# A change to a kernel

A Trainium2 kernel in Tile. Each change is traced through the code before it is run; then its result is given, and at the end why.

## The inputs

From the reference program:

~~~python
D_MODEL = 1024
BATCH = 1
SEQ = 1024
DEPTH = 1
HEAD_DIM = 64
MIX_WIDTH = D_MODEL
SB_WIDTH = MIX_WIDTH // 2
SB_HEADS = SB_WIDTH // HEAD_DIM
DF_V_DIM = 2 * HEAD_DIM
DF_WIDTH = MIX_WIDTH - SB_WIDTH
DF_HEADS = DF_WIDTH // DF_V_DIM
DF_QK_WIDTH = DF_HEADS * 2 * HEAD_DIM
IN_PROJ_WIDTH = 3 * SB_WIDTH + 2 * DF_QK_WIDTH + DF_WIDTH
SCALE = HEAD_DIM ** -0.5
Q_BLOCK = 128
ALIBI_SLOPES = tuple(2.0 ** (-8.0 * (h + 1) / DF_HEADS) for h in range(DF_HEADS))
N_GROUPS = 4
EXPERTS_PER_GROUP = 4
N_EXPERTS = N_GROUPS * EXPERTS_PER_GROUP
TOP_K_IN_GROUP = 2
D_EXPERT = D_MODEL // 2
PLE_DIM = 256
NORM_EPS = 1e-6
kernel_name = 'hymba_stickbreak_diffattn_hmoe_ple'
_drawn_inputs = setup_inputs
def setup_inputs(seed: int = 0) -> dict:
    key = jax.random.key(seed)
    ks = jax.random.split(key, 23)
    f32 = jnp.float32
    def nrm(k, shape, scale):
        return jax.random.normal(k, shape, f32) * scale
    def gain(k, shape):
        return 1.0 + 0.02 * jax.random.normal(k, shape, f32)
    return {
        'x': nrm(ks[0], (BATCH, SEQ, D_MODEL), 1.0),
        'p': nrm(ks[1], (DEPTH, BATCH, SEQ, PLE_DIM), 1.0),
        'g_mix': gain(ks[2], (DEPTH, D_MODEL)),
        'w_in': nrm(ks[3], (DEPTH, D_MODEL, IN_PROJ_WIDTH), D_MODEL ** -0.5),
        'lambda_q1': nrm(ks[4], (DEPTH, HEAD_DIM), 0.1),
        'lambda_k1': nrm(ks[5], (DEPTH, HEAD_DIM), 0.1),
        'lambda_q2': nrm(ks[6], (DEPTH, HEAD_DIM), 0.1),
        'lambda_k2': nrm(ks[7], (DEPTH, HEAD_DIM), 0.1),
        'g_sb_out': gain(ks[8], (DEPTH, SB_WIDTH)),
        'g_df_out': gain(ks[9], (DEPTH, DF_V_DIM)),
        'w_out': nrm(ks[10], (DEPTH, MIX_WIDTH, D_MODEL), MIX_WIDTH ** -0.5),
        'g_ffn': gain(ks[11], (DEPTH, D_MODEL)),
        'w_router_group': nrm(ks[12], (DEPTH, D_MODEL, N_GROUPS), D_MODEL ** -0.5),
        'b_router_group': nrm(ks[13], (DEPTH, N_GROUPS), 0.01),
        'w_router_expert': nrm(ks[14], (DEPTH, D_MODEL, N_EXPERTS), D_MODEL ** -0.5),
        'b_router_expert': nrm(ks[15], (DEPTH, N_EXPERTS), 0.01),
        'w_expert_gate': nrm(ks[16], (DEPTH, N_EXPERTS, D_MODEL, D_EXPERT), D_MODEL ** -0.5),
        'w_expert_up': nrm(ks[17], (DEPTH, N_EXPERTS, D_MODEL, D_EXPERT), D_MODEL ** -0.5),
        'w_expert_down': nrm(ks[18], (DEPTH, N_EXPERTS, D_EXPERT, D_MODEL), D_EXPERT ** -0.5),
        'g_ple': gain(ks[19], (DEPTH, D_MODEL)),
        'w_ple_gate': nrm(ks[20], (DEPTH, D_MODEL, D_MODEL), D_MODEL ** -0.5),
        'w_ple_proj': nrm(ks[21], (DEPTH, PLE_DIM, D_MODEL), PLE_DIM ** -0.5),
        'g_final': gain(ks[22], (D_MODEL,)),
    }
def setup_inputs(seed=0):
    import zlib
    import numpy as np
    out = dict(_drawn_inputs(seed))
    spreads = {}
    factors = {'lambda_q2': 3.162,
     'g_sb_out': 3.092,
     'g_df_out': 3.678,
     'g_ffn': 2.993,
     'b_router_group': 5.89,
     'b_router_expert': 8.0,
     'g_ple': 8.0,
     'g_final': 2.828}
    for name, (base, spread) in spreads.items():
        noise = np.random.default_rng([zlib.crc32(name.encode()), seed]).standard_normal(out[name].shape)
        drawn = base * np.exp(spread * noise) if base else spread * noise
        out[name] = __import__('jax').numpy.asarray(drawn.astype(out[name].dtype))
    for name, factor in factors.items():
        out[name] = (out[name] * factor).astype(out[name].dtype)
    return out
~~~

## The kernel

This version passes the check below. Parts that the changes do not touch are left out, as marked.

~~~python
LOG=[];IDLE=[]
import math
from contextlib import ExitStack
import concourse.bass as bass
import concourse.tile as tile
from concourse import mybir
FT = mybir.dt.float32
FR = mybir.dt.float32r
BF = mybir.dt.bfloat16
I32 = mybir.dt.int32
AF = mybir.ActivationFunctionType
OP = mybir.AluOpType
# ... lines 13 to 16 left out
S = 1024
NB = S // 128
# ... lines 19 to 28 left out
def bcast(ap, n):
    return bass.AP(tensor=ap.tensor, offset=ap.offset, ap=[[0, 128], [1, n]])
# ... lines 31 to 38 left out
def split(nc, hi, lo, src, eng=None):
    nc.scalar.activation(hi, src, AF.Copy)
    (eng or nc.vector).tensor_tensor(lo, src, hi.bitcast(FT), OP.subtract)
# ... lines 42 to 88 left out
def rmsnorm_rows(nc, pool, out, x, g, junk, tag):
    ss = pool.tile([128, 1], FT, name="ss", tag=tag + "ss")
    nc.scalar.activation(junk, x, AF.Square, accum_out=ss)
# ... lines 92 to 106 left out
def lambdas(k):
# ... lines 108 to 110 left out
    for i, a in enumerate((k.lambda_q1, k.lambda_k1, k.lambda_q2, k.lambda_k2)):
# ... lines 112 to 125 left out
def square(k, pa, b, ss):
    junk = pa.tile([128, D], FT, name="junk", bufs=1)
    k.nc.scalar.activation(junk, k.xt[b], AF.Square, accum_out=ss)
# ... lines 129 to 145 left out
    raw = k.wp.tile([128, NC, 128], FT, name="wraw", bufs=2)
# ... lines 147 to 149 left out
    hi = k.wp.tile([128, NC, 128], FR, name="whi", bufs=2)
    k.last_hi = k.nc.scalar.activation(hi, raw, AF.Copy)
    return hi
def split_lo(k, raw, hi, eng=None):
    lo = k.wp.tile([128, NC, 128], BF, name="wlo", bufs=2)
    k.last_lo = (eng or k.nc.vector).tensor_tensor(lo, raw, hi.bitcast(FT), OP.subtract)
    return lo
def load_w(k, col, eng=None):
    raw = load_raw(k, col)
    hi = split_hi(k, raw)
    return hi, split_lo(k, raw, hi, eng)
def group_items(k, W, spans, evac):
    nc = k.nc
    items = []
    for s0, s1 in spans:
# ... lines 165 to 167 left out
        def mm(c0, s0=s0, s1=s1, half=half, o=o, n=n, st=st):
# ... lines 169 to 178 left out
            if c0 == NC - 2:
                with k.tc.high_priority(offset=k.boost):
                    evac(s0, s1, ps)
        items += [(n / 512 * 1.3, lambda c0=c0, mm=mm: mm(c0)) for c0 in range(0, NC, 2)]
    return items
HALVES = ((0, 512), (512, 1024))
QUARTERS = ((0, 256), (256, 512), (512, 768), (768, 1024))
ROWS2 = ((0, 64), (64, 128))
def evac_k(k, P):
    nc = k.nc
    def f(s0, s1, ps):
        s = slice(s0, s1)
        for i, (a, b) in enumerate(ROWS2):
            oa, ob = ROWS2[1 - i]
            nc.scalar.activation(P.K[i][a:b, s], ps[a:b], AF.Copy)
            nc.vector.tensor_tensor(P.K[i][oa:ob, s], ps[a:b], P.K[i][a:b, s].bitcast(FT), OP.subtract)
    return f
def evac_q(k, P, scale):
    nc = k.nc
    def f(s0, s1, ps):
        s = slice(s0, s1)
        for i, (a, b) in enumerate(ROWS2):
# ... lines 201 to 207 left out
def evac_v(k, P):
    nc = k.nc
    def f(s0, s1, ps):
# ... lines 211 to 215 left out
        def turn():
            for j in range(n):
                nc.tensor.transpose(pt[:, j, :], vt[:, j * 128:(j + 1) * 128], k.ident)
            with k.tc.high_priority(offset=k.boost):
                if P.df:
                    split(nc, P.V[0][:, b0:b0 + n, :], P.V[1][:, b0:b0 + n, :], pt[:, :n])
                else:
                    p4 = pt.rearrange("p j (h d) -> p j h d", h=2)
                    for h in range(2):
                        split(nc, P.V[h][:, b0:b0 + n, 0:64], P.V[h][:, b0:b0 + n, 64:128], p4[:, :n, h, :])
        P.turns.append(turn)
    return f
def pair(k, p):
    P = Ctx()
    P.df, h = divmod(p, 4)
    P.h = h
    P.ch = 4 * P.df + h
    P.slope = 2.0 ** (-2.0 * (h + 1))
    if P.df:
        P.cols = (2048 + h * 128, 1536 + h * 128, 2560 + h * 128)
        P.qscale = 0.125 / P.slope
    else:
        P.cols = (512 + h * 128, h * 128, 1024 + h * 128)
        P.qscale = 0.125
    P.W = {}
    P.turns = []
    return P
PAIR_TILES = [f"{n}{i}" for n in ("K", "Qh", "Ql", "V") for i in range(2)]
def alloc_pair(k, P, pool):
    P.K = [pool.tile([128, S], FR, name=f"K{i}") for i in range(2)]
    P.Qh = [pool.tile([128, S], FR, name=f"Qh{i}") for i in range(2)]
    P.Ql = [pool.tile([128, S], FR, name=f"Ql{i}") for i in range(2)]
    P.V = [pool.tile([128, NB, 128], FR, name=f"V{i}") for i in range(2)]
def weights_item(k, P, i, eng=None):
    def f():
        P.W[i] = load_w(k, P.cols[i], eng)
    return (0.0, f)
def value_projection(k, P):
    g = group_items(k, lambda: P.W[2], HALVES, evac_v(k, P))
    turn = (0.45, lambda: P.turns.pop(0)())
    return g[:4] + [turn], g[4:] + [turn]
def key_query_projection(k, P):
    items = group_items(k, lambda: P.W[0], HALVES, evac_k(k, P))
    items.append(weights_item(k, P, 2))
    return items + group_items(k, lambda: P.W[1], HALVES, evac_q(k, P, P.qscale))
# ... lines 261 to 265 left out
def bank_z(k, df=True):
    k.nz += df
    third = df and k.nz % 3 == 0
    return k.pz.tile([128, 512], FT, name="zx" if third else "z", bufs=1 if third else 2)
def scores(k, P, c, i, c0, c1, mask):
    nc = k.nc
    z = bank_z(k, P.df)
# ... lines 273 to 275 left out
    nc.tensor.matmul(z[:, :wm], P.Qh[c][:, q], P.K[c][:, c0:c0 + wm], start=True, stop=False)
    nc.tensor.matmul(z[:, :wm], P.Ql[c][:, q], P.K[c][:, c0:c0 + wm], start=False, stop=not mask)
# ... lines 278 to 280 left out
def turn_rows(k, pr, rows, g, W):
# ... lines 282 to 285 left out
    for jj in range(2):
        j = 2 * g + jj
        for ii in range(2):
            if j <= 2 * pr + ii:
                nc.tensor.transpose(ps[:, jj, ii, :], rows[ii][:, j * 128:(j + 1) * 128], k.ident)
    with k.tc.high_priority(offset=k.boost):
        if g < pr:
            split(k.nc, hi, lo, ps)
        else:
            nc.gpsimd.memset(hi[:, 1, 0, :].bitcast(FT), 0.0)
            nc.gpsimd.memset(lo[:, 1, 0, :].bitcast(FT), 0.0)
            split(nc, hi[:, 0], lo[:, 0], ps[:, 0])
            split(nc, hi[:, 1, 1, :], lo[:, 1, 1, :], ps[:, 1, 1, :])
    W[g] = hi, lo
def sb_row_items(k, P, h, i, out):
    nc = k.nc
    n = (i + 1) * 128
    items = []
    st = {}
    ch = chunks_of(n)
    for c0, c1 in reversed(ch):
# ... lines 307 to 319 left out
        items.append(((c1 - c0) / 512 * 0.43, f))
    return items
def df_row_items(k, P, i, out):
    nc = k.nc
    n = (i + 1) * 128
    ch = chunks_of(n)
    items = []
    es, rs = [], []
    off = (NB - 1 - i) * 128
    for c in range(2):
        st = {}
        for x, (c0, c1) in enumerate(ch):
            def f(c=c, x=x, c0=c0, c1=c1, st=st):
# ... lines 333 to 340 left out
                if x < len(ch) - 1:
                    return
                if len(ch) == 2:
# ... lines 344 to 351 left out
                es.append(row)
                rs.append(r)
                if c == 0:
                    nc.scalar.activation(row[:, :n], row[:, :n], AF.Copy, scale=r)
                else:
                    nc.vector.scalar_tensor_tensor(es[0][:, :n], row[:, :n], r, es[0][:, :n],
                                                   op0=OP.mult, op1=OP.add)
                    out.append(es[0])
            items.append(((c1 - c0) / 512 * 0.43, f))
    return items
def units_of(k, P):
    units, OT = [], {}
    for pr in range(NB // 2):
        for h in range(1 if P.df else 2):
            u = Ctx()
            u.P, u.pr, u.h, u.rows, u.score, u.W = P, pr, h, [], [], {}
            for ii in range(2):
                i = 2 * pr + ii
                u.score.append((i, df_row_items(k, P, i, u.rows) if P.df else sb_row_items(k, P, h, i, u.rows)))
            u.turn = lambda g, u=u: turn_rows(k, u.pr, u.rows, g, u.W)
            u.value = lambda g, u=u: value(k, u, g, OT)
            u.last = P.df or h == 1
            u.finish = lambda u=u: finish_o(k, OT[u.pr], u.P, u.pr)
            units.append(u)
    return units
def value(k, u, g, OT):
    nc, P, h, pr = k.nc, u.P, u.h, u.pr
    nj = 2 * pr + 2
    if g == 0:
        u.po = k.ppv.tile([128, 256], FT, name="pv", bufs=1)
    po = u.po
    hi, lo = u.W.pop(g)
    for jj in range(2):
        j = 2 * g + jj
        wh, wl = (t[:, jj].rearrange("p a b -> p (a b)") for t in (hi, lo))
        v0, v1 = (P.V[0][:, j, :], P.V[1][:, j, :]) if P.df else (P.V[h][:, j, :], None)
        first, last = j == 0, j == nj - 1
        nc.tensor.matmul(po, v0, wh, start=first, stop=False)
        nc.tensor.matmul(po, v0, wl, start=False, stop=last and not P.df)
        if P.df:
            nc.tensor.matmul(po, v1, wh, start=False, stop=last)
    if g < pr:
        return
    if h == 0:
        OT[pr] = k.wk.tile([128, 256], FT, name="ot", bufs=3)
    ot = OT[pr]
    with k.tc.high_priority(offset=k.boost):
        if P.df:
            nc.scalar.activation(ot, po, AF.Copy)
        else:
            (a, b), (oa, ob) = ROWS2[h], ROWS2[1 - h]
            t = k.wk.tile([128, 256], FT, name="ofold", bufs=2)
            nc.scalar.activation(t[a:b], po[oa:ob], AF.Copy)
            nc.vector.tensor_tensor(ot[a:b], po[a:b], t[a:b], OP.add)
def attend_items(k, P):
    units = units_of(k, P)
    flat = lambda u: [x for _, row in u.score for x in row]
    np = 6 if P.df else 4
    items = flat(units[0])
    late = None
    ends = {}
    for n, u in enumerate(units):
        nxt = flat(units[n + 1]) if n + 1 < len(units) else []
        if late is not None:
            nxt.insert(min(1, len(nxt)), late[0])
            if late[1] is not None:
                nxt.insert(min(3, len(nxt)), (0.11, late[1]))
                ends[units[n - 1].pr] = len(items) + len(nxt)
        items += nxt
        T = [(0.43, lambda g=g, u=u: u.turn(g)) for g in range(u.pr + 1)]
        V = [(np * 0.15, lambda g=g, u=u: u.value(g)) for g in range(u.pr + 1)]
        items.append(T[0])
        for g in range(u.pr):
            items += [T[g + 1], V[g]]
        if n == 0:
            ends["v"] = len(items)
        late = (V[u.pr], u.finish if u.last else None)
    items += [late[0], (0.11, late[1])]
    return items, ends
class Mix:
# ... lines 432 to 437 stand in the diff
        self.nT = self.nV = 0
        self.emit = lambda c, f: f()
# ... lines 440 to 446 stand in the diff
            u.p, u.ready, u.turns, u.vals, u.wready = p, [], 0, 0, {}
            for i, row in u.score:
                n = (i + 1) * 128
                for x, (c, f) in enumerate(row):
                    self.S.append((u, c, f, n, x % len(chunks_of(n)) == len(chunks_of(n)) - 1, x))
                    main += c
            for g in range(u.pr + 1):
                self.T.append((u, g))
                self.V.append((u, g))
                main += 0.44 + (0.7 if P.df else 0.47)
            if u.last:
                self.F.append(u)
        self.tot["m", p], self.tot["p", p] = main, sum(x[1] for x in proj)
        self.done["m", p] = self.done["p", p] = 0.0
        self.P += [(p, *x) for x in proj]
    def ready_s(self):
        u = self.S[0][0]
        if not u.allowed():
            return None
        return self.zfree[0 if u.P.df else 1]
    def do_s(self):
        u, c, f, n, last, x = self.S.pop(0)
        self.emit(c, f)
        self.pe += c + 0.03
        w = c / 0.43 * 512
        self.done["m", u.p] += c
        act = lambda m: 0.2 + m / 1400
        dve = lambda m: 0.12 + m / 960
        if u.P.df:
            a = self.on("dve", self.pe, dve(w))
            if last:
                d = self.on("dve", a, 0.2)
                e = self.on("act", d, act(n))
                d = self.on("dve", e, 0.15)
                if x < len(chunks_of(n)):
                    self.on("act", d, act(n))
                else:
                    u.ready.append(self.on("dve", d, dve(n)))
        else:
            a = self.on("act", self.pe, 2 * act(w))
            if last:
                u.ready.append(self.on("pool", self.on("dve", a, 0.12 + 2 * n / 960) + 0.1, 0.15 + 1.9 * n / 1000))
        self.zfree = self.zfree[1:] + [a + 0.1]
    def ready_t(self):
        u, g = self.T[0]
        if len(u.ready) < 2 or self.nT - self.nV >= self.wt:
            return None
        return max(max(u.ready) + 0.1, self.tpfree[0])
    def do_t(self):
        u, g = self.T.pop(0)
        self.emit(0.44, lambda: u.turn(g))
        u.turns += 1
        self.nT += 1
        self.pe += 0.44
        self.done["m", u.p] += 0.44
        a = self.on("act", self.pe, 0.6, True)
        d = self.on("dve", a, 0.7, True)
        u.wready[g] = d + 0.15
        self.tpfree = self.tpfree[1:] + [d]
    def ready_v(self):
        u, g = self.V[0]
        if g not in u.wready or not u.values(g):
            return None
        return max(u.wready[g], self.pvfree[0] if g == 0 else 0.0)
    def do_v(self):
        u, g = self.V.pop(0)
        c = 0.7 if u.P.df else 0.47
        self.emit(c, lambda: u.value(g))
        u.vals += 1
        self.nV += 1
        self.pe += c
        self.done["m", u.p] += c
        if g == u.pr:
            a = self.on("act", self.pe, 0.4, True)
            self.pvfree = [a if u.P.df else self.on("dve", a, 0.45, True)]
# ... lines 522 to 533 stand in the diff
            return None
        return self.mmfree[0] if kind == "first" else 0.0
    def do_p(self):
        p, kind, c, f, ok = self.P.pop(0)
        f()
        self.pe += c
# ... lines 540 to 545 stand in the diff
    def share(self, what, p):
        t = self.tot[what, p]
        return p + (self.done[what, p] / t if t else 1.0)
    def run(self, until=lambda: False):
        do = {"v": self.do_v, "t": self.do_t, "s": self.do_s, "f": self.do_f, "p": self.do_p}
        get = {"v": self.ready_v, "t": self.ready_t, "s": self.ready_s, "f": self.ready_f, "p": self.ready_p}
        left = lambda: {x: q for x, q in zip("vtsfp", (self.V, self.T, self.S, self.F, self.P)) if q}
        while left() and not until():
            ready = {x: get[x]() for x in left()}
            ready = {x: t for x, t in ready.items() if t is not None}
            now = [x for x in "vtsf" if x in ready and ready[x] <= self.pe + 0.02]
            pick = now[0] if now else None
            if "p" in ready and ready["p"] <= self.pe + 0.02:
                m = self.share("m", self.V[0][0].p) if self.V else 1e9
                kind = self.P[0][1]
                if pick is None or kind == "weights" or self.share("p", self.P[0][0]) < m:
                    pick = "p"
            if pick is None:
                pick = min(ready, key=ready.get)
                IDLE.append((self.pe,max(self.pe,ready[pick])-self.pe,pick,self.V[0][0].p if self.V else -1)); self.pe = max(self.pe, ready[pick])
            t0=self.pe
            who=(self.V[0][0].p if self.V else -1)
            do[pick]()
            LOG.append((pick,t0,self.pe,who,dict(self.at)))
def run_pairs(k, Ps, qk, n, last):
    mix = Mix(k, 3)
    us = [units_of(k, P) for P in Ps[:n + 1]]
    every = [u for x in us for u in x]
    state = {"kq": 0, "v": {}}
    def proj(items, p, ok=None, end=None):
        out = []
        per = NC // 2
        for x, (c, f) in enumerate(items):
            kind = "last" if c > 1 and x % (per + 1 if end is None else per) == per - 1 else "mid"
            out.append([kind, c * 1.05, f, ok if x == 0 else None])
        return out
    for p in range(n + 1):
        P, Q = Ps[p], Ps[min(p + 1, n)]
        v0, v1 = value_projection(k, P)
        def group(items, ok, then):
            out = []
            for x, (c, f) in enumerate(items):
                kind = "first" if x == 0 else "last" if x == 3 else "mid"
                if x == len(items) - 1:
                    g = f
                    f = lambda g=g: (g(), then())
                out.append((kind, c * 1.05, f, ok if x == 0 else None))
            return out
        def counted(p, x):
            return lambda: state["v"].__setitem__((p, x), True)
        def alloc(Q=Q, p=p):
            alloc_pair(k, Q, qk[p % 2])
        def free(p=p):
            return p == 0 or all(u.vals == u.pr + 1 for u in us[p - 1])
        def load(Q, i):
            return ("weights", 0.0, weights_item(k, Q, i)[1], None)
        w0 = load(Q, 0)
        w1 = load(Q, 1)
        w2 = load(Q, 2)
        turns = [("mid", 0.45, v[4][1], None) for v in (v0, v1)]
        for x in range(2):
            kd, c, f, ok = turns[x]
            turns[x] = (kd, c, lambda f=f, p=p, x=x: (f(), state["v"].__setitem__((p, x), True)), ok)
# ... lines 609 to 626 stand in the diff
        mix.add_pair(P, p, us[p], items)
    for x, u in enumerate(every):
        before = every[x - 2] if x >= 2 else None
        u.allowed = lambda u=u, before=before: state["kq"] >= u.p and (before is None or before.turns == before.pr + 1)
    return mix
def run_items(*streams):
    tot = [sum(c for c, _ in s) or 1.0 for s in streams]
    pos = [0] * len(streams)
    done = [0.0] * len(streams)
    while True:
        live = [i for i in range(len(streams)) if pos[i] < len(streams[i])]
        if not live:
            return
        i = min(live, key=lambda x: (done[x] + 0.5 * streams[x][pos[x]][0]) / tot[x])
        c, f = streams[i][pos[i]]
        f()
        done[i] += c
        pos[i] += 1
def finish_o(k, ot, P, pr):
    nc = k.nc
    q = slice(pr * 256, (pr + 1) * 256)
    nc.sync.dma_start(k.oT_d[P.ch][:, q], ot)
    sums = k.sums[pr // 2][:, pr % 2 * 256:pr % 2 * 256 + 256]
    if P.df or P.ch:
# ... lines 651 to 657 stand in the diff
        if P.ch < 3:
            return
        sq = sums
    ps = bank_z(k, P.df)
    for i in range(2):
        nc.tensor.matmul(ps[:, i:i + 1], sq[:, i * 128:(i + 1) * 128], k.ones, start=True, stop=True)
    nc.scalar.activation(k.ss[:, 2 * pr:2 * pr + 2, max(P.ch - 3, 0)], ps[:, 0:2], AF.Copy,
                         scale=1.0 if P.df else 0.25)
def distances(k):
    nc = k.nc
    k.dist = k.ac.tile([128, S], FT, name="dist")
    nc.gpsimd.iota(k.dist, pattern=[[1, S]], base=-(S - 128), channel_multiplier=-1,
                   allow_small_or_imprecise_dtypes=True)
    big = k.rows.tile([128, S], FT, name="row")
    nc.vector.tensor_scalar(big, k.dist, 0.0, NEG, op0=OP.is_gt, op1=OP.mult)
    nc.vector.tensor_tensor(k.dist, k.dist, big, OP.add)
def first_pair(k, P, pa, pp):
    nc = k.nc
    k.xt, k.ht = {}, {b: pa.tile([128, D], FT, name="ht", bufs=8) for b in range(NB)}
    row, g = pa.tile([1, D], FT, name="grow", bufs=1), pa.tile([128, D], FT, name="gmix", bufs=1)
    one = pa.tile([1, 128], FT, name="one", bufs=1)
    nc.scalar.dma_start(row, k.g_mix)
    nc.vector.memset(one, 1.0)
    consts(k, pa)
    raw = []
    for b in range(NB):
        load_x(k, pa, b)
        if b in (1, 3):
            raw.append(load_raw(k, P.cols[b // 2]))
    ps = [pp.tile([128, 512], FT, name="tpa") for _ in range(2)]
    for x in range(2):
        nc.tensor.matmul(ps[x], one, row[:, x * 512:(x + 1) * 512], start=True, stop=True)
    ss, r, steps = {}, {}, {}
    def squares(*bs):
        for b in bs:
            square(k, pa, b, ss[b])
    def factors(*bs):
        n = len(bs)
        s = pa.tile([128, n], FT, name=f"ss{bs[0]}", bufs=1)
        st = rstd_steps(nc, pa, s, D, [128, n], f"a{bs[0]}")
        y = next(st)
        for i, b in enumerate(bs):
            ss[b], r[b], steps[b] = s[:, i:i + 1], y[:, i:i + 1], st
    def ahead(b, n=99):
        for _, _ in zip(range(n), steps[b]):
            pass
    def norm(b, parts=1):
        return normed(k, b, r[b], g, parts)
    tp, do = {}, {}
    def turn(b):
        for c in (0, 4):
            do[b, c] = halves(k, b, c, turned(k, pp, b, c))
    def upper(b):
        for c in (0, 4):
            do[b, c][0]()
    def lower(b):
        for c in (0, 4):
            ahead_if()
            do[b, c][1]()
    coming = [None]
    def ahead_if(n=3):
        if coming[0] is not None:
            ahead(coming[0], n)
    for bs in ((0, 1), (2, 3), (4, 5, 6, 7)):
        factors(*bs)
    squares(0, 1)
    for b in range(2):
        for x in range(2):
            f = slice(x * 512, (x + 1) * 512)
            nc.vector.tensor_tensor(k.ht[b][:, f], k.xt[b][:, f], ps[x], OP.mult)
            if b:
                ahead(0, 3)
    for x in range(2):
        nc.scalar.activation(g[:, x * 512:(x + 1) * 512], ps[x], AF.Copy)
    whi = [split_hi(k, raw[0])]
    ahead(0)
    for b in range(2):
        nc.vector.tensor_scalar(k.ht[b], k.ht[b], r[b], None, op0=OP.mult)
        for c in (0, 4):
            tp[b, c] = turned(k, pp, b, c)
# ... lines 738 to 749 left out
    P.W = {0: (whi[0], wlo[0])}
    ev = (evac_k(k, P), evac_q(k, P, P.qscale))
    K, Q = ([f for _, f in group_items(k, lambda i=i: P.W[i], QUARTERS, ev[i])] for i in range(2))
# ... lines 753 to 755 left out
        P.W[1] = whi[1], wlo[1]
    squares(4)
    for q in range(4):
        k0, q0 = K[4 * q:4 * q + 4], Q[4 * q:4 * q + 4]
# ... lines 760 to 789 left out
def phase_attention(k, moe, pq):
    nc, tc = k.nc, k.tc
    k.boost = 150
# ... lines 793 to 796 left out
    k.hT = [[hp.tile([128, 4, 512], FR, name=f"hT{h}{x}") for x in range(2)]
            + [hp.tile([128, NC, 512], BF, name=f"hT{h}2")] for h in range(2)]
    out.hp = hp
    k.wp = k.right.enter_context(tc.tile_pool(name="wp", bufs=2, side="right"))
# ... lines 801 to 806 left out
    P = Ps[0]
# ... lines 808 to 815 left out
    k.wk = pool("wk", 2)
# ... lines 817 to 821 left out
    k.ppv = pool("ppv", 1, space=PSUM)
# ... lines 823 to 828 left out
    def first(p):
# ... lines 830 to 838 left out
    wo = [f for _, f in out_weights(k)]
    last = [[out_constants] + wo[:4] + [lambda: out.space(0)], wo[4:] + [lambda: out.space(1)]]
    distances(k)
    mix = run_pairs(k, Ps, qk, 7, last)
    for u in (mix.S[0][0], *(x[0] for x in mix.S)):
        if u.h == 0 and u.pr == 0 and not hasattr(u, "begun"):
            u.begun = False
    begin = mix.do_s
    def do_s():
        u = mix.S[0][0]
        if getattr(u, "begun", True) is False:
            u.begun = True
            first(u.p)
        begin()
    mix.do_s = do_s
    with tc.manual_schedule(engines={mybir.EngineType.PE}):
        mix.run(lambda: not mix.P and len(mix.F) <= 3)
    rest = []
    mix.emit = lambda c, f: rest.append((c, f))
    mix.run(lambda: len(mix.F) <= 2)
    mid = len(rest)
    mix.run()
    out.normed(0)
    run_items(rest[:mid], out.items(0)[1:])
    run_items(rest[mid:], out.items(1) + out.items(2))
# ... lines 864 to 871 left out
    for b in range(3, NB):
# ... lines 873 to 877 left out
        run_items(out.items(b))
# ... lines 879 to 885 left out
        raw = k.wp.tile([128, D], FT, name="wraw", bufs=2)
# ... lines 887 to 892 left out
class OutPhase:
    def __init__(self, k):
        self.k, self.st = k, ExitStack()
        self.wk = self.pool("dwk", 2)
# ... lines 897 to 937 left out
        k, nc, wk = self.k, self.k.nc, self.wk
        self.rs[qt] = rstd_of(nc, wk, k.ss[:, 2 * qt:2 * qt + 2, :], 128, [128, 2, 5], "o")
    def normed(self, b):
        k, nc, wk = self.k, self.k.nc, self.wk
# ... lines 942 to 959 left out
        split(nc, oh, ol, raw, nc.gpsimd if b > 1 else nc.vector)
# ... lines 961 to 983 left out
    def items(self, b):
# ... lines 985 to 990 left out
        if b:
            at = (2, 5) if b == NB - 1 else (5, 7)
            p.insert(at[0], (2.7, lambda: self.tail(b - 1)))
            p.insert(at[1], (0.5, lambda: self.routes(b - 1)))
# ... lines 995 to 997 left out
    def turn(self, b, c):
# ... lines 999 to 1004 left out
        split(nc, xT[:, c:c + 4, 0, :], xT[:, c:c + 4, 1, :], tp.rearrange("p (c q) -> p c q", c=4))
        if b == NB - 1:
            if c == 0:
                self.sq = self.wk.tile([128, 2], FT, name="sq2", bufs=1)
            nc.scalar.activation(self.h2[b % 2][:, f], x1[:, f], AF.Square, accum_out=self.sq[:, c // 4:c // 4 + 1])
    def tail(self, b):
        k, nc, wk = self.k, self.k.nc, self.wk
        x1, xT = self.X1[b], self.x1T
        last = b == NB - 1
        for c in range(4 if last else 0, NC, 4):
# ... lines 1015 to 1021 left out
        if last:
            ss = self.sq[:, 0:1]
            nc.vector.tensor_tensor(ss, ss, self.sq[:, 1:2], OP.add)
# ... lines 1025 to 1032 left out
def route_consts(k):
# ... lines 1034 to 1043 left out
    split(nc, k.wr[:, :, 0:20], k.wr[:, :, 20:40], wr)
# ... lines 1045 to 1075 left out
    k.slots = p.tile([128, 2, 2, 16], FT, name="slots")
# ... lines 1077 to 1086 left out
def route(k, b, lg, rstd):
# ... lines 1088 to 1130 left out
    for i, o in enumerate((o1, o2)):
# ... lines 1132 to 1140 left out
    for rows, lo, n, x in (((0, 128), 0, 128, 32), ((0, 64), 128, 64, 64), ((64, 128), 128, 64, 64)):
        for i, (row, ids) in enumerate(put):
# ... lines 1143 to 1145 left out
    for i, o in enumerate((o1, o2)):
        nc.gpsimd.tensor_copy(k.chose[:, i, b, :], o)
def route_tail(k, rt):
# ... lines 1149 to 1173 left out
    P = tile([128, 16, 16], "p")
# ... lines 1175 to 1184 left out
    for x, g in enumerate(GROUPS):
        for t, at, m in rest_rows(g):
            m = rest_rows(g)[1][1] if t != g[-1] else m
            nc.vector.tensor_scalar(k.idxo[at:at + m, x:x + 1], k.put[0:m, 1, t:t + 1], S - 1, None,
# ... lines 1189 to 1231 left out
def ple_weights(k, raws):
# ... lines 1233 to 1236 left out
    for c in range(2):
        raw = raws.tile([128, D], FT, name="mrawd", bufs=3)
        nc.sync.dma_start(raw, k.w_ple_proj[0, c * 128:(c + 1) * 128, :])
        split(nc, k.plh[:, c], k.pll[:, c], raw)
def ple_front(k, b, bank):
# ... lines 1242 to 1247 left out
    split(nc, ph, pw, tp[:, 0:2])
# ... lines 1249 to 1252 left out
    pv, wv = top(ph), top(k.plh)
# ... lines 1254 to 1261 left out
def nothing():
    pass
def rest_rows(group):
    step = 64 if REST[group[0]] > 32 else 32
    return [(t, x * step, REST[t]) for x, t in enumerate(group)]
class Moe:
# ... lines 1268 to 1274 left out
        self.py = self.pool("mpy", 1, space=PSUM)
# ... lines 1276 to 1281 left out
    def turn(self, xr, rows, places, c):
# ... lines 1283 to 1287 left out
        for t, lo, n, p0 in places:
# ... lines 1289 to 1291 left out
            with k.tc.high_priority(offset=150):
                nc.scalar.activation(hi[s], src, AF.Copy)
                last = nc.vector.tensor_tensor(bl[s], src, hi[s].bitcast(FT), OP.subtract)
        return last
# ... lines 1296 to 1299 left out
    def prepare(self, t):
# ... lines 1301 to 1304 left out
        for x, g in enumerate(GROUPS):
            if t == g[0]:
                parts = rest_rows(g)
                rows = sum(parts[-1][1:])
# ... lines 1309 to 1311 left out
                places = [(u, 128, n, at) for u, at, n in parts]
# ... lines 1313 to 1326 left out
        k, nc, wp = self.k, self.k.nc, self.wp
# ... lines 1328 to 1334 left out
    def weights(self, i, eng=None):
        nc, wp = self.k.nc, self.wp
        if i not in self.raw:
            self.load(i)
        W = []
        for raw, nm in zip(self.raw.pop(i), "gu"):
            hi = wp.tile([128, NC, 128], FR, name="mhi" + nm)
            bl = wp.tile([128, NC, 128], BF, name="mbl" + nm)
            split(nc, hi, bl, raw, eng)
# ... lines 1344 to 1346 left out
        k, nc, wp = self.k, self.k.nc, self.wp
# ... lines 1348 to 1351 left out
    def weights_down(self, i, eng=None):
        nc, wp = self.k.nc, self.wp
# ... lines 1354 to 1356 left out
        split(nc, wh, wl, self.rawd.pop(i), eng)
        self.Wd[i] = wh, wl
    def gate_up(self, i, between):
# ... lines 1360 to 1364 left out
        for x, (hi, bl) in enumerate(self.W.pop(i)):
            hv = top(hi)
            for c in range(NC):
                between.pop((x * NC + c, 0), nothing)()
                nc.tensor.matmul(ps[:, x], hi[:, c], xh[:, c], start=(c == 0), stop=False)
                between.pop((x * NC + c, 1), nothing)()
# ... lines 1371 to 1374 left out
        with self.k.tc.high_priority(offset=150):
# ... lines 1376 to 1383 left out
    def down(self, i, hid, ya, yb):
# ... lines 1385 to 1389 left out
        first, last = f == 0, f == 3
        S2 = [slice(hf * 512, (hf + 1) * 512) for hf in range(2)]
        out, rest = [], []
        for a, b, s in zip(ya, yb, S2):
            out.append(lambda s=s, a=a: mm(a, hh[:, 0:128], wh[:, s], start=first, stop=False))
            for x in (0, 256):
                u, v = slice(x, x + 256), slice(s.start + x, s.start + x + 256)
                out.append(lambda a=a, u=u, v=v: mm(a[:, u], hv[:, 0:128], wl[:, v], start=False, stop=False))
                out.append(lambda a=a, u=u, v=v: mm(a[:, u], hl, wv[:, v], start=False, stop=last and u.start > 0))
            rest.append(lambda s=s, b=b: mm(b, hh[:, 128:256], wh[:, s], start=first, stop=False))
            rest.append(lambda s=s, b=b: mm(b, hv[:, 128:256], wl[:, s], start=False, stop=last))
        return out, (rest if REST[t] else [])
    def finish(self, t, ya, yb):
# ... lines 1403 to 1406 left out
        with k.tc.high_priority(offset=150):
# ... lines 1408 to 1420 left out
        self.wp = self.pool("mw", 2)
# ... lines 1422 to 1430 left out
    def run(self):
# ... lines 1432 to 1435 left out
        for i in range(1, n + 2):
# ... lines 1437 to 1442 left out
            f, at = 0, {}
            if i >= 2:
# ... lines 1445 to 1453 left out
                at = {(w + x, 0): g for x, g in enumerate(do)}
                at.update(zip([(x, 0) for x in ((0, 2, 3, 5), (0, 2, 3, 14), (0, 1, 2, 3), (10, 11, 12, 13))[f]], pairs))
            for x in {2: (1, 4), 3: (1, 15)}.get(i % 4, ()):
                if todo:
                    assert (x, 0) not in at
                    at[x, 0] = todo.pop(0)
# ... lines 1460 to 1462 left out
            if i < n:
                hid[i] = self.gate_up(i, at)
            for x in sorted(at):
                at[x]()
# ... lines 1467 to 1473 left out
def phase_rest(k):
    nc, tc = k.nc, k.tc
    with tc.tile_pool(name="rs", bufs=1) as sp, tc.tile_pool(name="rp", bufs=1, space=PSUM) as pp:
# ... lines 1477 to 1481 left out
        with tc.For_i(0, n, 1) as i:
# ... lines 1483 to 1527 left out
            for c in range(NC):
                for x, w in enumerate((wg, wu)):
# ... lines 1530 to 1565 left out
def phase_final(k):
    nc, tc = k.nc, k.tc
    with tc.tile_pool(name="fk", bufs=2, reuse_waits="tile") as wk, \
# ... lines 1569 to 1582 left out
        def front(b):
            x2 = X2[b]
            for i, yg in enumerate(Y.pop(b)):
                nc.vector.scalar_tensor_tensor(x2, yg, k.wts[:, i, b:b + 1], x2, op0=OP.mult, op1=OP.add)
            hh, hl = (wk.tile([128, NC, 128], t, name=n, bufs=3) for n, t in (("h3h", FR), ("h3l", BF)))
            for c in range(0, NC, 4):
# ... lines 1589 to 1591 left out
                split(nc, hh[:, c:c + 4], hl[:, c:c + 4], tp)
            H[b] = hh, hl
            ss = wk.tile([128, 1], FT, name="fss")
            nc.scalar.activation(wk.tile([128, D], FT, name="fo"), x2, AF.Square, accum_out=ss)
            R[b] = rstd_of(nc, wk, ss, D, [128, 1], "f")
        def gate(b):
# ... lines 1598 to 1607 left out
            for x, (at, n) in enumerate(cuts):
                f = slice(at, at + n)
# ... lines 1610 to 1615 left out
                eng = nc.gpsimd if b == NB - 1 and x == 0 else nc.vector
                eng.tensor_tensor(gt[:, f], gt[:, f], pt[:, f], OP.mult)
                eng.tensor_tensor(gt[:, f], X2[b][:, f], gt[:, f], OP.add)
                nc.scalar.activation(o[:, f], gt[:, f], AF.Square, accum_out=ss[:, x:x + 1])
# ... lines 1620 to 1624 left out
        def finish(b):
            gt, o, ss = G.pop(b)
            r = rstd_of(nc, wk, ss[:, 0:1], D, [128, 1], "e")
            for q, (at, n) in enumerate([(0, D)] if b < NB - 1 else [(0, 512), (512, 512)]):
                f = slice(at, at + n)
# ... lines 1630 to 1648 left out
def hybrid_kernel(tc, ins, out, dbg={}):
    k = Ctx()
    k.tc, k.nc = tc, tc.nc
    for n, a in ins.items():
# ... lines 1653 to 1656 left out
    with ExitStack() as ctx:
# ... lines 1658 to 1688 left out
        for f in todo:
            last = f()
        with k.tc.issue_after(last.ins):
# ... lines 1692 to 1704 left out
def kernel(**inputs):
# ... lines 1706 to 1712 left out
    for name in _INS:
        a = _np.ascontiguousarray(inputs[name])
        arrays[f"in_{name}_dram"] = a
        args[name] = nc.dram_tensor(f"in_{name}_dram", a.shape, _mybir.dt.from_np(a.dtype),
                                    kind="ExternalInput").ap()
    outs = []
    for i, (shape, dtype) in enumerate(_OUTS):
        dt = _mybir.dt.from_np(_np.dtype(dtype))
        outs.append(nc.dram_tensor(f"out_{i}_dram", shape, dt, kind="ExternalOutput").ap())
# ... lines 1722 to 1725 left out
~~~

## The check

Each version is built for the chip and then run in the instruction-level simulator with its race detector on. The run must end, and the outputs must be finite and agree with the reference within bounds. A version can fail by a data race, a semaphore race, a deadlock, NaN or inf, wrong values, a read of memory that it has not written, or a refusal by the build. The simulator fills memory that was never written with NaN and refuses most reads of bytes that still belong to an earlier tile. Tile gives a tile its slot at its first write; tiles of one tag take their slots in the order in which the code first writes them, while other ready work may be reordered; a deadlock over slots is found when the kernel is built.

## Change 1, to the kernel above

~~~diff
--- before.py
+++ after.py
@@ -432,6 +432,7 @@
     def __init__(self, k, wt):
         self.k, self.wt = k, wt
         self.pe, self.at = 0.0, {"act": 0.0, "dve": 0.0, "pool": 0.0}
+        self.runs = {x: [] for x in self.at}
         self.S, self.T, self.V, self.F, self.P = [], [], [], [], []
         self.zfree, self.tpfree, self.pvfree, self.mmfree = [0.0] * 3, [0.0] * 2, [0.0], [0.0] * 2
         self.done, self.tot = {}, {}
@@ -440,7 +441,10 @@
     def on(self, eng, ready, dur, first=False):
         start = max(self.at[eng], ready)
         self.at[eng] = start + dur
-        return (min(start, ready + 0.7) if first else start) + dur
+        if first:
+            start = max([ready] + [t1 for t0, t1 in self.runs[eng] if t0 <= ready < t1])
+        self.runs[eng] = self.runs[eng][-12:] + [(start, start + dur)]
+        return start + dur
     def add_pair(self, P, p, units, proj):
         main = 0.0
         for u in units:
@@ -522,12 +526,15 @@
             u.out = self.pvfree[0]
     def ready_f(self):
         u = self.F[0]
-        return u.out + 1.0 if u.vals == u.pr + 1 else None
+        if u.vals < u.pr + 1:
+            return None
+        return max(u.out + 2.0, self.zfree[0 if u.P.df else 1])
     def do_f(self):
         u = self.F.pop(0)
         self.emit(0.11, u.finish)
-        self.on("act", self.pe, 0.4)
-        self.pe += 0.3 if u.P.df or u.P.ch == 3 else 0.0
+        if u.P.df or u.P.ch == 3:
+            self.pe += 0.3
+            self.zfree = self.zfree[1:] + [self.on("act", self.pe, 0.25)]
     def ready_p(self):
         p, kind, c, f, ok = self.P[0]
         if ok is not None and not ok():
@@ -540,6 +547,8 @@
         self.done["p", p] += c
         if kind == "weights":
             self.on("dve", self.on("act", self.pe + 4.0, 1.1), 1.25)
+        if kind == "split":
+            self.on("dve", self.on("act", self.pe + 3.0, 1.1), 1.25)
         if kind == "last":
             a = self.on("act", self.pe, 1.2, True)
             self.mmfree = self.mmfree[1:] + [self.on("dve", a, 1.3, True)]
@@ -609,18 +618,21 @@
         for u in us[p]:
             u.values = lambda g, p=p: (p, g // 2) in state["v"]
         if p == n:
-            items = group(v0[:4], None, nothing) + [turns[0]] + [("mid", 0.0, f, None) for f in last[0]]
-            items += group(v1[:4], None, nothing) + [turns[1]] + [("mid", 0.0, f, None) for f in last[1]]
+            wo = [[("split", 0.0, f, None) for f in fs] for fs in last]
+            g = group(v1[:4], None, nothing)
+            items = group(v0[:4], None, nothing) + wo[0][:3] + g[:2] + [turns[0]] + wo[0][3:] + g[2:] + wo[1][:3]
+            items += [turns[1]] + wo[1][3:]
             mix.add_pair(P, p, us[p], items)
             break
         K = group_items(k, lambda Q=Q: Q.W[0], HALVES, evac_k(k, Q))
         QQ = group_items(k, lambda Q=Q: Q.W[1], HALVES, evac_q(k, Q, Q.qscale))
         nothing_ = lambda: None
         kq = ("mid", 0.0, lambda p=p: state.__setitem__("kq", p + 1), None)
-        items = [w0] + group(v0[:4], None, nothing_) + [turns[0], w1] + group(v1[:4], None, nothing_)
+        g = group(v1[:4], None, nothing_)
+        items = [w0] + group(v0[:4], None, nothing_) + [w1] + g[:2] + [turns[0]] + g[2:]
         items += [("mid", 0.0, alloc, free)]
         g = group(K[:4], None, nothing_)
-        items += g[:1] + [turns[1]] + g[1:] + group(K[4:], None, nothing_) + [w2]
+        items += g[:2] + [turns[1]] + g[2:] + group(K[4:], None, nothing_) + [w2]
         items += group(QQ[:4], None, nothing_) + group(QQ[4:], None, nothing_) + [kq]
         for u in us[p]:
             u.values = lambda g, p=p: (p, g // 2) in state["v"]
@@ -651,7 +663,8 @@
         sq = k.wk.tile([128, 256], FT, name="sq", bufs=2)
     else:
         sq = sums
-    nc.scalar.activation(sq, ot, AF.Square)
+    with k.tc.high_priority(offset=k.boost):
+        nc.scalar.activation(sq, ot, AF.Square)
     if not P.df:
         if P.ch:
             nc.gpsimd.tensor_tensor(sums, sums, sq, OP.add)
~~~

### Trace

1. The diff, hunk by hunk.
- `Mix.__init__`: new `self.runs`, a dict of lists for act, dve and pool.
- `on`: the `first=True` answer now comes from recorded intervals.
- `ready_f`/`do_f`: finish becomes ready at `max(u.out + 2.0, zfree[...])`. `zfree` rotates after a finish that uses a z bank.
- `do_p`: new kind `"split"`.
- `run_pairs`, last pair: output-weight items are interleaved with the v1 group, and both turns move.
- `run_pairs`, other pairs: `turns[0]` moves behind `g[:2]` of v1. `turns[1]` moves from behind one to behind two K pieces.
- `finish_o`: the Square is emitted under `high_priority`. Tags touched: `sq` (2), `ot` (3), `z`/`zx`.

2. `on`: is any name undefined, or can any value be malformed? `self.runs = {x: [] for x in self.at}` has the keys act, dve and pool, which are the only names passed. The `max` argument always contains `ready`. With `first`, start is `ready` or the end of a covering run. These numbers are only planner time and no emitted instruction carries them. Their effect is the order in which the items are emitted, which PE keeps under `manual_schedule`, so the question becomes which orders are legal.

3. `ready_f`: is `u.out` set when it is read? `do_v` sets it in the branch `g == u.pr`, and V is popped in order, so `vals == pr + 1` implies it was set. `zfree` has three entries at all times: one is dropped and one added. Indices 0 and 1 exist.

4. Can finish be starved? `ready_s` returns `self.zfree[0 if u.P.df else 1]`, and `ready_f` is at least the same kind of value. `now[0]` follows "vtsf", and `min` keeps the first on a tie. So within one branch type, F loses to every allowed S. F runs only when S is disallowed, when S is empty, or at a pair boundary of unlike type. S is disallowed until `state["kq"] >= u.p`, and while `before.turns` is incomplete. The lag therefore grows, and its slot effect needs following.

5. What does a lagging finish hold? `ot` has 3 slots. The fourth `ot` needs the first one's DMA and Square. Neither waits on a PE instruction of its own finish; they need only `ot` written and, for Square, an `sq` slot. The PE order is manual, but ACT and DMA work is placed when ready, so Square #1 can go ahead of value #4's evacuation, and the new boost favours that. In SB pairs `sq` is read by the gpsimd add, so no PE work is involved. In DF pairs `sq` is released by `nc.tensor.matmul(ps[:, i:i + 1], sq[...], k.ones, ...)`, which sits in PE order.

6. DF chain with numbers. Evacuating `ot` k needs Square k-3, which needs the `sq` slot of k-5, which needs PE finish k-5. `pv` has one buffer, so PE value k+1 needs `ot` k. A cycle therefore needs value k+1 on PE before finish k-5, with six finishes outstanding. A pair has four finishes (pr 0..3).
- Trip 1 (first DF pair, unit 0): nothing is outstanding within this type.
- Middle: S empties for pair p while V trails it by about two units, and the next pair's S waits for `kq`. That item closes the projection list, paced by `self.share("p", ...) < m`. During this gap F has no S above it, so old finishes drain.
- Last pair: at most four of its own, plus perhaps one carried over.

Six outstanding is out of reach of this rhythm as far as it can be worked by hand; the exact planner order cannot be fully replayed because `ready_v`'s inputs depend on every cost. A small risk stays.

7. Can the finish's own bank deadlock? `bank_z` counts `k.nz` at emission, so finish and scores take `z`/`zx` slots in the order in which PE writes them. Finish's matmul waits for Square, which waits for an earlier `ot`, whose value matmuls precede in PE order. Release is by `nc.scalar.activation(k.ss[...], ps[:, 0:2], ...)`, which depends on that matmul only. No back edge appears.

8. `do_f` without the former unconditional `on`: for SB `ch` 0..2, `finish_o` returns at `if P.ch < 3` without a bank, which matches the new condition `P.df or P.ch == 3`. The accounting agrees with the code.

9. Ordinary pair items. `v0[:4]`, then w1, two v1 pieces, `turns[0]`, two v1 pieces. Does `P.turns.pop(0)` find the right entry? `evac` runs when `c0 == NC - 2`, the fourth piece. At `turns[0]` only v0's entry is present; v1's is appended in `g[3]`. `turns[1]` comes after it, inside K's group at piece 2, before K's own evac at piece 4. Both pops are right, and neither list is empty.

10. w1 now precedes `turns[0]`. `whi` and `wlo` have 2 buffers holding P.W[2] and Q.W[0]; Q.W[1] waits for the v1 matmuls. Can this block `turns[0]` and so block `g[2:]`? `turns[0]` needs `vt` and `pt`, not a `whi` slot, and its evacuation is boosted, different-tag work on ACT and VectorE that may go before the waiting split. The old order also had w1 before all of v1, with score evacuations passing it. PE has no instruction for w1. No cycle follows.

11. `alloc` gate: `free` needs all values of pair p-1. Those need `(p-1, 1)`, set by `turns[1]` in the list of p-1, which lies earlier in P. `ready` therefore cannot be empty for want of that. `turns[1]` lies behind the alloc of its own list, but that alloc waits only for p-1. The condition closes.

12. Last pair. Assuming eight weight pieces, `last[0]` has six entries: constants, four weights, `space(0)`. Order: v0, [constants, w0, w1], v1 pieces 0-1, turn 0, [w2, w3, space(0)], v1 pieces 2-3, [w4..w6], turn 1, [w7, space(1)]. Slicing 3 and 3: keeps everything once. Every first-half weight item still follows all of v0, and every second-half item still follows all v1 matmuls. If these tiles reuse `hT` of each half, the order of last reader and new writer holds. The bodies of `out_weights` and `space` are left out. `turns[1]` reads `vt` and `k.ident`, not `hT`.

13. Kind `"split"`: tuples keep four fields; `ready_p` returns 0.0 for it and `c` is 0.0, so `tot` is unchanged. After `turns[1]` the remaining two have p share n+1, which is never below m, yet they are picked when nothing else is ready or V is empty. The loop ends.

14. Stopping rules: the first run stops at `not mix.P and len(mix.F) <= 3`, so pr 0 of the last pair is finished before `out.normed(0)`. `rest[:mid]` ends with pr 1 finished before items(1), which needs rows 256-383. If S ran out earlier, `rest` is merely shorter; `run_items` accepts an empty stream.

15. Square under priority: `ot` is written before and `sums` is ordered by tracked dependencies. Priority changes choice among ready work only, and `k.boost` is set to 150 at the start of the phase. All numerical operands and shapes are unchanged.

16. Weighing: every data access keeps its producer before it. The riskiest point is the delayed finish against `sq` (2) and `ot` (3), closed by Square and DMA not needing their own PE work and by the `kq` gate that drains F. The residual risk is a build deadlock over slots. The forecast is a pass.

Verdict before the run: it passes the check (chance of passing: 85 in 100).

### Result

The version deadlocked.

~~~text
DeadlockException: Deadlock detected!
Tile od02_5684 (needed by I-5685, InstDMACopy from kernel.py::940) is waiting for a slot of tag 'hT02' of pool 'hT' (bufs=1); all of that tag's slots are held by hT02_80.
Tile od10_5776 (needed by I-6265, InstDMACopy from kernel.py::984) is waiting for a slot of tag 'hT10' of pool 'hT' (bufs=1); all of that tag's slots are held by hT10_81.
Tile sq_6091 (needed by I-6092, InstActivation from kernel.py::667) is waiting for a slot of tag 'sq' (without tag= or offset=, a tile's tag is its name) of pool 'wk' (bufs=2); all of that tag's slots are held by sq_6077, sq_6084.
Tile ot_4640 (needed by I-4641, InstActivation from kernel.py::400) is waiting for a slot of tag 'ot' (without tag= or offset=, a tile's tag is its name) of pool 'wk' (bufs=3); all of that tag's slots are held by ot_4209, ot_4449, ot_4514.
Tile whi_4849 (needed by I-4850, InstActivation from kernel.py::151) is waiting for a slot of tag 'whi' (without tag= or offset=, a tile's tag is its name) of pool 'wp' (bufs=2); all of that tag's slots are held by whi_4289, whi_4623.
Tile wraw_5237 (needed by I-5238, InstDMACopy from kernel.py::147) is waiting for a slot of tag 'wraw' (without tag= or offset=, a tile's tag is its name) of pool 'wp' (bufs=2); all of that tag's slots are held by wraw_4847, wraw_4903.
Tile pv_4796 (needed by I-4797, InstMatmult from kernel.py::389) is waiting for a slot of tag 'pv' (without tag= or offset=, a tile's tag is its name) of pool 'ppv' (bufs=1); all of that tag's slots are held by pv_4627.
If the tiles on a line above must be live at the same time, raise bufs= for their tag or give some of them another tag.
  line 1735, in kernel: with _tile.TileContext(nc) as tc:
~~~

## Trying a fix

Step 4 saw the starvation, and step 6 has the chain but bounds it wrongly. The `kq` gate drains nothing: `sq_6077`, `sq_6084` and waiting `sq_6091` come long after `ot_4640` and `pv_4796`. `ready_f` must win ties, and values must stop while finishes are outstanding.

~~~diff
--- before.py
+++ after.py
@@ -510,4 +510,6 @@
     def ready_v(self):
         u, g = self.V[0]
+        if g == 0 and sum(x.vals == x.pr + 1 for x in self.F) >= 3:
+            return None
         if g not in u.wready or not u.values(g):
             return None
@@ -559,9 +561,9 @@
         do = {"v": self.do_v, "t": self.do_t, "s": self.do_s, "f": self.do_f, "p": self.do_p}
         get = {"v": self.ready_v, "t": self.ready_t, "s": self.ready_s, "f": self.ready_f, "p": self.ready_p}
-        left = lambda: {x: q for x, q in zip("vtsfp", (self.V, self.T, self.S, self.F, self.P)) if q}
+        left = lambda: {x: q for x, q in zip("vtfsp", (self.V, self.T, self.F, self.S, self.P)) if q}
         while left() and not until():
             ready = {x: get[x]() for x in left()}
             ready = {x: t for x, t in ready.items() if t is not None}
-            now = [x for x in "vtsf" if x in ready and ready[x] <= self.pe + 0.02]
+            now = [x for x in "vtfs" if x in ready and ready[x] <= self.pe + 0.02]
             pick = now[0] if now else None
             if "p" in ready and ready["p"] <= self.pe + 0.02:
~~~

A finish now beats a score on a tie, and no unit's values start with three finishes outstanding, so the finish five back always precedes on PE and frees its `sq`, then `ot` and `pv`. The planner cannot empty `ready`: the blocked case always has a finish with a time. The risk is a different split between the manual order and `rest`, or a second slot fault from the moved turns. A pass is likely. Chance of passing: 83 in 100.

The patched version passed the check.

The pass confirms that the cycle is gone; the patched version was not run on a chip. The guard at `g == 0` cures the fault by bounding completed units. "The `kq` gate drains nothing" is too strong: a finish can be picked while S is held; the gate sets no bound. Given up are some early values, and scores placed ahead of ready finishes. Neither the guard nor the reordering ran alone.

## Why change 1 failed

The deciding rule comes from the code and the message: where PE order is manual, a slot must not wait for PE work placed behind its waiter. Before the change `ready_f` returned `u.out + 1.0` and ignored `zfree`, so a finish could go in while an allowed score still waited for a bank. That likely protected these lines, though nothing in them bounded the outstanding units.

On a chip. The build stops while the instructions are being ordered, so no program exists and nothing reaches a chip.

On a chip. The build stops while the instructions are being ordered, so no program exists and nothing reaches a chip.

The trace in hindsight. Step 6 set out the chain with six outstanding finishes, then dismissed it: "Six outstanding is out of reach of this rhythm". It assumed that "old finishes drain" while `kq` holds S back. `run` does not guarantee that: `pick = "p"` overrides a ready F when the projection share is behind, V and T also stand before F, and S returns once `kq` is set. No line in `ready_v` of the failing version counts completed units in `self.F`. Units carried over from one DF pair add to the next pair's four, so "A pair has four finishes" is no bound.

Step 4 saw that F loses to an allowed S of its own branch type, but did not compare this with the old `u.out + 1.0`. The patched version supplies both the missing precedence and the missing bound.

Step 7's "No back edge appears" left out `sq`, whose release is a PE matmul that can stand behind a later `pv`. Step 16's closing through the `kq` gate is false for the same reason as step 6's. Step 8's "The accounting agrees with the code" holds for the z bank only: `finish_o` still runs its Square on ScalarE for SB `ch` 0..2, and the new `do_f` books no ScalarE time for it.

To carry over. When a change delays the readers that free a slot on a manually ordered engine, add up the slots along the chain and look for a line that bounds the outstanding units; a planner's estimated times or usual rhythm are no bound.
